# A change to a kernel

A Trainium2 kernel in Tile. Each change is traced through the code before it is run; then its result is given, and at the end why.

## The inputs

From the reference program:

~~~python
D_MODEL = 1024
BATCH = 1
SEQ = 1024
DEPTH = 1
RW_HEADS = 8
RW_HEAD_DIM = 64
RW_DIM = RW_HEADS * RW_HEAD_DIM
RW_DECAY_LORA = 64
RW_A_LORA = 64
RW_GATE_LORA = 128
RW_SIZES = (RW_DIM, RW_DIM, RW_DIM, RW_DECAY_LORA, RW_A_LORA, RW_GATE_LORA)
RW_COLS = 3 * RW_DIM + RW_DECAY_LORA + RW_A_LORA + RW_GATE_LORA
RW_GN_EPS = 64e-5
DSA_HEADS = 8
DSA_LATENT = 128
DSA_Q_DIM = DSA_HEADS * DSA_LATENT
IDX_HEADS = 4
IDX_DIM = 64
TOPK_MAX = 256
Q_BLOCK = 128
REL_BUCKETS = 32
REL_MAX_DIST = 128
IN_SIZES = (RW_COLS, DSA_Q_DIM, DSA_LATENT, IDX_HEADS * IDX_DIM, IDX_DIM, IDX_HEADS, D_MODEL, D_MODEL)
IN_COLS = RW_COLS + DSA_Q_DIM + DSA_LATENT + IDX_HEADS * IDX_DIM + IDX_DIM + IDX_HEADS + 2 * D_MODEL
PEER_HEADS = 8
PEER_N_KEYS = 128
PEER_N_EXPERTS = PEER_N_KEYS * PEER_N_KEYS
PEER_KEY_DIM = 128
PEER_HALF = PEER_KEY_DIM // 2
PEER_TOPK = 16
PEER_CHUNK = 128
LN_EPS = 1e-5
DEEPNORM_ALPHA = (2.0 * DEPTH) ** 0.25
DEEPNORM_BETA = (8.0 * DEPTH) ** -0.25
~~~

The reference program's inputs, by name, type and shape:

~~~text
x: float32 [1, 1024, 1024]
c: float32 [1, 1024]
w_ada: float32 [1, 1024, 6144]
b_ada: float32 [1, 6144]
w_in: float32 [1, 1024, 5316]
rw_mu: float32 [1, 1792]
rw_w0: float32 [1, 512]
rw_w2: float32 [1, 64, 512]
rw_a0: float32 [1, 512]
rw_a2: float32 [1, 64, 512]
rw_g2: float32 [1, 128, 512]
rw_k_k: float32 [1, 512]
rw_k_a: float32 [1, 512]
rw_r_k: float32 [1, 8, 64]
rw_gn_g: float32 [1, 512]
rw_gn_b: float32 [1, 512]
dsa_kv_g: float32 [1, 128]
idx_k_g: float32 [1, 64]
idx_k_b: float32 [1, 64]
rel_bias: float32 [32, 8]
w_br_a: float32 [1, 512, 1024]
w_br_b: float32 [1, 1024, 1024]
w_out: float32 [1, 1024, 1024]
ln1_g: float32 [1, 1024]
ln1_b: float32 [1, 1024]
peer_wq: float32 [1, 1024, 1024]
peer_keys: float32 [1, 8, 2, 128, 64]
peer_u: float32 [1, 16384, 1024]
peer_v: float32 [1, 16384, 1024]
ln2_g: float32 [1, 1024]
ln2_b: float32 [1, 1024]
~~~

## The kernel

This version passes the check below. Parts that the changes do not touch are left out, as marked.

~~~python
import math
from contextlib import ExitStack, nullcontext
import numpy as np
import concourse.bass as bass
import concourse.tile as tile
from concourse import mybir
F32 = mybir.dt.float32
F32R = mybir.dt.float32r
BF = mybir.dt.bfloat16
I32 = mybir.dt.int32
U32 = mybir.dt.uint32
AF = mybir.ActivationFunctionType
OP = mybir.AluOpType
AX = mybir.AxisListType
PSUM = bass.MemoryType.PSUM
# ... lines 16 to 20 left out
GB = 3
RB = 2
WB = 3
EXTRA = 10
ALB = 2
AB = 12
LAG = 4
EARLY = 128
M1 = 3
J0 = 4
JF = 0
TAIL = 0
REUSE = "tile"
ONV = (2, 7)
MODV = 6
MIDDLE = 300
MWB = 3
PA = 2
SQ = 6
# ... lines 40 to 46 stand in the diff
NG = 3
TD = NG * 128
DN = 1024 - TD
CUT = 384
PAIRS = 3
BIG = 1.0e30
NEG = -3.0e38
# ... lines 54 to 58 left out
_COLS = {}
def _t5_bucket(n):
    n = np.maximum(n, 0)
    nf = np.maximum(n, 1).astype(np.float32)
    large = 16 + (np.log(nf / np.float32(16)) / np.float32(math.log(128 / 16)) * np.float32(16)).astype(np.int32)
    return np.where(n < 16, n, np.minimum(large, 31))
def _consts():
    parts, at = [], 0
    def add(name, m):
        nonlocal at
        m = np.asarray(m, np.float32)
        full = np.zeros((128, m.shape[1]), np.float32)
        full[: m.shape[0]] = m
        parts.append(full)
        _COLS[name] = (at, m.shape[1])
        at += m.shape[1]
    r = np.arange(128)
# ... lines 76 to 81 left out
    add("smask", np.where(t < 64, (s % 64) < (t % 64), (s % 64) <= (t % 64)))
    t64 = np.arange(64)[None, :]
# ... lines 84 to 86 left out
        add(f"lev{l}", (s6 // (2 * m) == t64 // (2 * m)) & (s6 % (2 * m) < m) & (t64 % (2 * m) >= m))
    add("id64", s % 64 == t64)
    add("blk", same)
    add("cen", np.eye(128) - same / 64.0)
    exp = np.zeros((8, 4, 128))
    for p in range(4):
# ... lines 93 to 104 stand in the diff
    more[:, 1024:1152] = np.eye(128)
    more[:, 1152:1280] = t
# ... lines 107 to 112 stand in the diff
PC = {}
def _pc():
    at = 0
    for name, n in (("mu", 14), ("a0", 4), ("kk", 4), ("ka", 4), ("rk", 4), ("gng", 4), ("gnb", 4),
                    ("cT", 8), ("bada", 48), ("ln1g", 8), ("ln1b", 8)):
        PC[name] = (at, n)
        at += n
    return at
NPC = _pc()
RW = {"kvg": (0, 128), "ikg": (128, 64), "ikb": (192, 64),
      "ln1g": (256, 1024), "ln1b": (1280, 1024), "ln2g": (2304, 1024), "ln2b": (3328, 1024),
      "bada": (4352, 6144), "gng": (10496, 512)}
def layout(i):
    f = lambda n: np.asarray(i[n], dtype=np.float32)
    cc = np.ascontiguousarray
# ... lines 128 to 137 left out
    def coltiles(m):
        return cc(np.stack([ktile(m[:, j:j + 128]) for j in range(0, m.shape[1], 128)]))
# ... lines 140 to 143 left out
    out["wz"] = np.concatenate([coltiles(m) for m in (rw, q, ga, gb)])
    out["wkvx"] = ktile(np.concatenate([kv, ki, wi, np.zeros((1024, 60), np.float32), qi], 1))
# ... lines 146 to 152 left out
    out["pc"] = cc(np.concatenate(cols, 1))
    out["rows"] = cc(np.concatenate([f("dsa_kv_g")[0], f("idx_k_g")[0], f("idx_k_b")[0],
# ... lines 155 to 175 left out
def body(tc, a, out, dbg=None, ntiles=8, mark=lambda s: None):
# ... lines 177 to 181 left out
    gp = pool("gp", 1)
# ... lines 183 to 185 left out
    stg = p1.enter_context(tc.tile_pool(reuse_waits=REUSE, name="stg", bufs=2))
    cst = p1.enter_context(tc.tile_pool(reuse_waits=REUSE, name="cst", bufs=1))
    def pacc():
        return banks[0].tile([128, 512], F32, name="acc", bufs=2)
# ... lines 190 to 195 left out
    mm = nc.tensor.matmul
    V, A, G = nc.vector, nc.scalar, nc.gpsimd
    copy = lambda o, i, **k: A.activation(o, i, AF.Copy, **k)
    pc = cst.tile([128, NPC], F32, name="pc")
    nc.sync.dma_start(pc, a["pc"])
    def col(name, j=0, n=1):
        at, _ = PC[name]
# ... lines 203 to 218 left out
    def mod_slice(k, t, sd):
        pm = prw()
        parts = 9 - MODV
        acc = sd.tile([128, parts, 256], F32, name="macc", bufs=2)
# ... lines 223 to 234 left out
    def mod_rest(mp):
# ... lines 236 to 241 left out
        for g in range(4):
            accs[g] = mp.tile([128, 1024], F32, name="macc", bufs=2)
            for n in range(2):
                part = accs[g][:, n * 512:n * 512 + 512]
                for k in range(0, 8, 2):
                    wt = mp.tile([128, 2, 512], F32, name="mw", bufs=MWB)
                    at = (2 + g) * 1024 + n * 512
# ... lines 249 to 254 left out
                yield
# ... lines 256 to 260 left out
        yield
# ... lines 262 to 268 left out
        nc.tensor.transpose(pm[0:24, 0:128], modc[:, 24:48], ident)
        nc.tensor.transpose(pm[0:16, 128:256], aln, ident)
        rows = mp.tile([128, 256], F32, name="mrows")
        copy(rows[0:24, 0:128], pm[0:24, 0:128])
        copy(rows[0:16, 128:256], pm[0:16, 128:256])
        nc.sync.dma_start(modD[0:24], rows[0:24, 0:128])
        nc.sync.dma_start(modD[24:40], rows[0:16, 128:256])
        yield
    modD = tc.dram_tile([40, 128], F32, name="modD")
    def mod_row(dst, n):
        src = modD[8 * n:8 * n + 8, :].rearrange("a b -> (a b)")[None, :]
        nc.sync.dma_start(dst, src.to_broadcast([128, 1024]))
    C = cst.tile([128, NC_COLS], F32, name="C")
    def con(name, lo=0, hi=None, part=slice(0, 128)):
        at, n = _COLS[name]
        return C[part, at + lo: at + (n if hi is None else hi)]
    def rowb(dst, name, parts=128):
        at, n = RW[name]
        nc.sync.dma_start(dst, a["rows"][0:1, at:at + n].to_broadcast([parts, n]))
    ident, iota = (base.tile([128, 128], F32, name=n) for n in ("ident", "iota"))
    ranks = base.tile([128, 3, 16], BF, name="ranks")
    eps_ln = base.tile([128, 1], F32, name="eps_ln")
    omu = cst.tile([128, 14], F32, name="omu")
    ha0, oka = (cst.tile([128, 4], F32, name=n) for n in ("ha0", "oka"))
    aln = cst.tile([128, 16], F32, name="aln")
    pre_b = cst.tile([128, 640], BF, name="pre_b")
# ... lines 295 to 300 stand in the diff
        nc.sync.dma_start(ident, a["more"][:, 1024:1152])
        nc.sync.dma_start(C, a["consts"])
        V.memset(eps_ln, LN_EPS)
        V.memset(eps_gn, GN_EPS)
        V.tensor_copy(ident_b, ident)
        V.tensor_scalar(omu, col("mu", 0, 14), -1.0, 1.0, op0=OP.mult, op1=OP.add)
# ... lines 307 to 309 left out
        nc.sync.dma_start(ind8.rearrange("p a b -> p (a b)"), a["more"][:, 1328:1360])
        V.memset(pre_b, 1.0)
        pre = stg.tile([128, 512], F32, name="zs")
        nc.sync.dma_start(pre[:, 0:128], a["more"][:, 0:128])
        V.tensor_copy(pre_b[:, 0:128], pre[:, 0:128])
        nc.sync.dma_start(iota, a["more"][:, 1152:1280])
        rowb(gnx.rearrange("p a b -> p (a b)"), "gng", 8)
        V.tensor_tensor(gnx, gnx, spread(), op=OP.mult)
        more = stg.tile([128, 512], F32, name="zs")
# ... lines 319 to 327 stand in the diff
        pb = ptp()
# ... lines 329 to 341 stand in the diff
    wix = cst.tile([128, 8, 4], F32, name="wix")
    carry = cst.tile([128, 14], F32, name="carry")
    V.memset(carry, 0.0)
    ST = cst.tile([128, 4, 64], F32, name="ST")
    V.memset(ST, 0.0)
    def split_w(src, n):
        parts = []
        for c in range(0, n, 512):
            raw = wts.tile([128, 512], F32, name="wraw")
            nc.sync.dma_start(raw, src[:, c:c + 512])
            hi = wts.tile([128, 512], F32R, name="whi", bufs=3)
            lo = wts.tile([128, 512], F32R, name="wlo", bufs=3)
            copy(hi, raw)
            G.tensor_tensor(lo, raw, hi.bitcast(F32), op=OP.subtract)
# ... lines 356 to 367 left out
    gaD, gbD, qD, qiD, yaD, ybD, mbD, sgD, rwD, bvD, glD = ({} for _ in range(11))
    for H in range(2):
        rwD[H] = tc.dram_tile([4 // NP, 5, NP, 128, 512], F32, name=f"rwD{H}")
        bvD[H] = tc.dram_tile([4, 128, 512], F32, name=f"bvD{H}")
        glD[H] = tc.dram_tile([128, 512], F32, name=f"glD{H}")
        sgD[H] = tc.dram_tile([4, 128, 512], F32, name=f"sgD{H}")
        qD[H] = tc.dram_tile([8, 128, 512], F32, name=f"qD{H}")
        qiD[H] = tc.dram_tile([2, 2, 128, 512], F32R, name=f"qiD{H}")
        gaD[H] = tc.dram_tile([8, 128, 512], F32, name=f"gaD{H}")
        gbD[H] = tc.dram_tile([8, 128, 512], F32, name=f"gbD{H}")
        mbD[H] = tc.dram_tile([8, 128, 512], F32, name=f"mbD{H}")
        yaD[H] = tc.dram_tile([4, 128, 512], F32, name=f"yaD{H}")
        ybD[H] = tc.dram_tile([8, 128, 512], F32, name=f"ybD{H}")
    xaD = [tc.dram_tile([128, 1024], F32, name=f"xaD{i}") for i in range(NG)]
    h2D = [tc.dram_tile([128, 1024], F32, name=f"h2D{i}") for i in range(NG)]
    xaT = tc.dram_tile([128, 8, DN], F32, name="xaT")
    def split_act(hi, lo, src):
        ins = copy(hi, src)
        return ins, V.tensor_tensor(lo, src, hi.bitcast(F32), op=OP.subtract)
    def tanh_half(dst, src, bias=0.0):
        A.activation(dst, src, AF.Tanh, scale=0.5, bias=bias)
        G.tensor_scalar(dst, dst, 0.5, 0.5, op0=OP.mult, op1=OP.add)
    def h_slice(H, k, hi, lo, xt=None):
# ... lines 391 to 394 left out
    def kv_index(H, act_of, zp, after=lambda: None):
# ... lines 396 to 426 left out
        A.activation(sm, sm, AF.Sqrt, bias=eps_ln)
# ... lines 428 to 446 left out
    def zphase1(H, hh, zp, side, pace):
# ... lines 448 to 476 left out
        for p in range(4):
            pl = pacc()
# ... lines 479 to 490 left out
            pl = pacc()
# ... lines 492 to 525 left out
    def zphase2(H, act, js, side=iter(())):
        for j in js:
# ... lines 528 to 531 left out
            if j < 22:
                A.activation(zs, pt, AF.Copy, scale=-(128 ** -0.5))
                dst = qD[H][j - 14]
            else:
                A.activation(zs, pt, AF.Tanh, scale=0.5)
                dst = (gaD if j < 30 else gbD)[H][(j - 22) % 8]
            nc.sync.dma_start(dst, zs)
    anchors = [[], [], []]
    def rwkv(i, hf, rp, yp, ys):
        H, tt = divmod(i, 4)
# ... lines 542 to 565 left out
        pr = rp.tile([128, U, 3, 64], F32, name="pr")
# ... lines 567 to 584 left out
        at, x, m, qq = bb, r, kp, kk
# ... lines 586 to 591 left out
        V.tensor_tensor(w, at, lev(0), op=OP.mult)
# ... lines 593 to 620 left out
        bt = ed[:, 0:2 * W].rearrange("p (e a b) -> p e a b", e=2, a=U)
# ... lines 622 to 674 left out
    def staggered(gens, lag):
        live, n = [], 0
        while gens or live:
            if gens and n % lag == 0:
                live.append(gens.pop(0))
            live = [g for g in live if next(g, live) is not live]
            n += 1
    def rwkv_out(i, y, rp):
        H, tt = divmod(i, 4)
# ... lines 684 to 700 left out
        r2 = rp.tile([128, 768], F32, name="pr")[0:8, 0:128]
# ... lines 702 to 704 left out
        px, pg = prw(), prw()
# ... lines 706 to 709 left out
        V.tensor_tensor(yf, yf, px, op=OP.mult)
        G.tensor_tensor(yf, yf, bv, op=OP.add)
        V.tensor_tensor(yf, yf, pg, op=OP.mult)
# ... lines 713 to 715 left out
    def indexer(tiles, masks, work):
        nt = len(tiles)
        sco = {}
        for i in tiles:
# ... lines 720 to 723 left out
            for j in range(2):
                qi = work("qi").rearrange("p (n e b) -> p n e b", n=2, e=2)
                src = qiD[H][j, :, :, tt * 128:tt * 128 + 128].rearrange("n (e p) b -> p (n e) b", e=2)
# ... lines 727 to 742 left out
            V.tensor_tensor(s_[:, i * 128:n], s_[:, i * 128:n], con("caus_neg"), op=OP.add)
# ... lines 744 to 794 left out
        yield
        for u, i in enumerate(tiles):
# ... lines 797 to 801 left out
            for k0 in range(0, i + 1, 4):
                kn = min(4, i + 1 - k0)
                tp = ptp(BF)
                for k in range(kn):
                    nc.tensor.transpose(tp[:, k * 128:(k + 1) * 128], eq[:, (k0 + k) * 128:(k0 + k + 1) * 128], ident_b)
                copy(et[:, k0:k0 + kn, :].rearrange("p a b -> p (a b)"), tp[:, 0:kn * 128])
            se = work("se")
            for c0 in range(0, n, 512):
                wd = min(512, n - c0)
                pp = ptp()
                last = (c0 + wd) // 128 - 1
                for k in range(last + 1):
                    lo = max(0, k * 128 - c0)
                    r0 = 0 if k * 128 >= c0 else 128
                    mm(pp[:, lo:wd], lhsT=et[:, k, :], rhs=pre_b[:, r0:r0 + wd - lo], start=k == 0, stop=k == last)
                V.scalar_tensor_tensor(se[:, c0:c0 + wd], pp[:, :wd], need[:, u:u + 1], eq[:, c0:c0 + wd],
                                       op0=OP.is_le, op1=OP.mult)
            V.scalar_tensor_tensor(s_[:, :n], s_[:, :n], tf[:, u:u + 1], se[:, :n], op0=OP.is_le, op1=OP.subtract)
            copy(s_[:, :n], s_[:, :n], scale=BIG)
            yield i
    def attn(i, h, ap, mask):
# ... lines 823 to 829 stand in the diff
        pt = ap.tile([128, 512 * (H + 1)], F32, name="p", bufs=3)
        first = 3.0e38
        for c0 in range(0, n, 512):
            wd = min(512, n - c0)
            pl = ptp()
            bt = [k for k in (i - 1, i) if k >= 0 and c0 <= k * 128 < c0 + wd]
# ... lines 836 to 842 stand in the diff
                                   op1=OP.min, scale=1.0, scalar=first, accum_out=sm[:, j:j + 1])
            first = sm[:, j:j + 1]
        A.activation(pt[:, :n], pt[:, :n], AF.Exp, scale=-1.0, bias=first, accum_out=sm[:, 2:3])
        V.reciprocal(sm[:, 3:4], sm[:, 2:3])
        copy(pt[:, :n], pt[:, :n], scale=sm[:, 3:4])
        yield
        pTs = []
        for k0 in range(0, i + 1, 4):
            kn = min(4, i + 1 - k0)
            tp = ptp()
            for k in range(kn):
                nc.tensor.transpose(tp[:, k * 128:(k + 1) * 128], pt[:, (k0 + k) * 128:(k0 + k + 1) * 128], ident)
            pT = ap.tile([128, 512], F32, name="pT", bufs=2)
            copy(pT[:, :kn * 128], tp[:, :kn * 128])
            pTs.append(pT)
        py = pacc()
# ... lines 859 to 862 left out
        copy(yb, py[:, 0:128])
        nc.sync.dma_start(ybD[H][h, :, tt * 128:tt * 128 + 128], yb)
    def load_split(dst, src, n):
        for k in range(n):
            st = stg.tile([128, 512], F32, name="xt")
            nc.sync.dma_start(st, src[k])
            split_act(dst[:, 0, k, :], dst[:, 1, k, :], st)
    def merge_b(H, bz, rest):
        yb = bz.tile([128, 2, 8, 512], F32R, name="big")
        load_split(yb, ybD[H], 8)
        for d in range(8):
# ... lines 874 to 880 left out
            next(rest, None)
        for _ in rest:
            pass
    def merge(H, y, bz, mp, side, ties):
# ... lines 885 to 893 left out
        for d in range(8):
# ... lines 895 to 899 left out
            gt = stg.tile([128, 512], F32, name="zs")
            nc.sync.dma_start(gt, gaD[H][d])
            V.scalar_tensor_tensor(gt, gt, 1.0, pt, op0=OP.add, op1=OP.mult)
            ins = V.tensor_tensor(gt, gt, mb, op=OP.add)
            if H:
                anchors[2].append(ins)
# ... lines 906 to 912 stand in the diff
            w = split_w(a["wout"][d], 1024)
            pt = pacc()
            proj(pt, w, (mg[:, 0], mg[:, 1]), 8)
            xt = stg.tile([128, 512], F32, name="xt")
            nc.sync.dma_start(xt, a["xT"][:, d, t0:t0 + 512])
            copy(xt, xt, scale=ALPHA)
            if d == SQ:
                A.activation(mp.tile([128, 1], F32, name="sqrt"), eps_ln, AF.Sqrt)
# ... lines 921 to 927 stand in the diff
        if H == 0:
            for _ in side:
                pass
            for j, n in enumerate((3, 4, 1, 0)):
                mod_row(rows[j], n)
        for _ in ties:
            pass
        xns = []
        for tt in range(4):
            pl = [pacc(), pacc()] if tt == PA else [prw(), prw()]
            for d in range(8):
                nc.tensor.transpose(pl[d // 4][:, d % 4 * 128:(d % 4 + 1) * 128], vt[:, d, tt * 128:tt * 128 + 128], ident)
            xn = mp.tile([128, 1024], F32, name="xn", bufs=4)
            xns.append(xn)
            layernorm(xn, pl, mp)
            for n in range(2):
                pl = ptp()
                for d in range(4):
                    nc.tensor.transpose(pl[:, d * 128:(d + 1) * 128], xn[:, (4 * n + d) * 128:(4 * n + d + 1) * 128], ident)
                copy(hl[:, 4 * n:4 * n + 4, tt * 128:tt * 128 + 128], pl.rearrange("p (a b) -> p a b", a=4))
        c0 = min(512, max(0, TD - t0))
        dst = slice(t0 + c0 - TD, t0 + 512 - TD)
        for d in range(8):
# ... lines 951 to 954 left out
            split_act(h2T[:, 0, d, :], h2T[:, 1, d, :], h2)
        if c0 < 512:
            for n in range(2):
                G.dma_start(h2TD[:, n, :, dst], h2T[:, n, :, c0:])
        for tt, xn in enumerate(xns[:max(0, NG - 4 * H)]):
            i = H * 4 + tt
            for n, to in enumerate((xaD[i], h2D[i])):
                o = mp.tile([128, 1024], F32, name="xo", bufs=XOB)
                V.tensor_tensor(o, xn, rows[2 * n], op=OP.mult)
                G.tensor_tensor(o, o, rows[2 * n + 1], op=OP.add)
                nc.sync.dma_start(to, o)
        for h in range(8):
            w = split_w(a["wq"][h], 1024)
            pt = pacc()
            proj(pt, w, (h2T[:, 0], h2T[:, 1]), 8)
# ... lines 970 to 975 stand in the diff
            nc.sync.dma_start(xaT[:, d, dst], xa[:, c0:])
    def layernorm(dst, src, mp):
        st = mp.tile([128, 16], F32, name="lnst", bufs=2)
        for n in range(2):
            V.bn_stats(st[:, 6 * n:6 * n + 6], src[n])
        V.bn_aggr(st[:, 12:14], st[:, 0:12])
        A.activation(st[:, 14:15], st[:, 13:14], AF.Sqrt, bias=eps_ln)
        V.reciprocal(st[:, 14:15], st[:, 14:15])
        V.scalar_tensor_tensor(st[:, 15:16], st[:, 12:13], -1.0, st[:, 14:15], op0=OP.mult, op1=OP.mult)
        for n in range(2):
            A.activation(dst[:, n * 512:(n + 1) * 512], src[n], AF.Identity, scale=st[:, 14:15], bias=st[:, 15:16])
    def retrieve(i, keysT, tp_, then):
        v16 = tp_.tile([128, 16, 16], F32, name="v16")
        i16 = tp_.tile([128, 16, 16], U32, name="i16")
        for h2_ in range(4):
            qT = tp_.tile([128, 2, 128], F32, name="qT", bufs=2)
# ... lines 992 to 997 left out
            sc = tp_.tile([128, 4, 128], F32, name="sc", bufs=2)
            for e in range(2):
                copy(sc[:, e:4:2, :], pts[e][:, 0:2, :])
            if "s" in dbg:
                nc.sync.dma_start(dbg["s"][i * 128:(i + 1) * 128, 4 * h2_:4 * h2_ + 4, :], sc)
            s2 = tp_.tile([128, 4, 128], F32, name="s2")
# ... lines 1004 to 1006 left out
            for g, j in js:
                V.match_replace(out=s2[:, g, :], in_to_replace=v16[:, j, 0:8], in_values=sc[:, g, :], imm_value=NEG)
# ... lines 1009 to 1014 left out
            yield
        cand = tp_.tile([128, 8, NCAND], F32, name="cand")
        at = 0
        for a0 in range(8):
            nb = ROWS_B[a0]
            V.tensor_tensor(cand[:, :, at:at + nb], v16[:, 1:16:2, 0:nb],
                            v16[:, 0:16:2, a0:a0 + 1].to_broadcast([128, 8, nb]), op=OP.add)
            at += nb
        V.tensor_tensor(cand[:, :, at:at + 8], v16[:, 0:16:2, 8:16], v16[:, 1:16:2, 0:1].to_broadcast([128, 8, 8]),
                        op=OP.add)
        fb = tp_.tile([128, 16, 16], BF, name="fb")
        V.tensor_copy(fb, i16)
        df = tp_.tile([128, 16, 16], BF, name="df")
        V.tensor_copy(df[:, :, 0:1], fb[:, :, 0:1])
        V.tensor_tensor(df[:, :, 1:16], fb[:, :, 1:16], fb[:, :, 0:15], op=OP.subtract)
        tv = tp_.tile([128, 8, 16], F32, name="tv")
        pos = tp_.tile([128, 8, 16], U32, name="pos16")
        s2 = tp_.tile([128, 8, NCAND], F32, name="s2c")
        for h in range(8):
            V.max(out=tv[:, h, 0:8], in_=cand[:, h, :])
        for h in range(8):
            V.match_replace(out=s2[:, h, :], in_to_replace=tv[:, h, 0:8], in_values=cand[:, h, :], imm_value=NEG)
# ... lines 1037 to 1042 left out
        yield
        posb = tp_.tile([128, 128], BF, name="posb")
        V.tensor_copy(posb, pos.rearrange("p a b -> p (a b)"))
        wide = lambda name: tp_.tile([128, 64, 16], BF, name=name)
        def ranks_up_to(src, n):
            x = wide("wx")
            copy(x, src[:, :, None].to_broadcast([128, 64, 16]))
            ge = wide("ge")
            V.tensor_tensor(ge, x, ranks[:, n:n + 1, :].to_broadcast([128, 64, 16]), op=OP.is_ge)
            return ge
        def weighted(ge, wt, dst):
# ... lines 1054 to 1064 stand in the diff
        for u in range(2):
            sl = slice(64 * u, 64 * u + 64)
            first, second = (df[:, 8 * u + n:8 * u + 8:2, None, :].to_broadcast([128, 4, 16, 16]) for n in range(2))
            ge = ranks_up_to(posb[:, sl], 0)
            weighted(ge, first, i1[:, sl])
            weighted(ge, ranks[:, 1:2, None, :].to_broadcast([128, 4, 16, 16]), start[:, sl])
            V.tensor_tensor(posb[:, sl], posb[:, sl], start[:, sl], op=OP.subtract)
            weighted(ranks_up_to(posb[:, sl], 2), second, i2[:, sl])
        gates = tp_.tile([128, 128], F32, name="gates")
        gv = gates.rearrange("p (a b) -> p a b", a=8)
        V.tensor_tensor(gv, tv, tv[:, :, 0:1].to_broadcast([128, 8, 16]), op=OP.subtract)
        A.activation(gates, gates, AF.Exp)
        gs = tp_.tile([128, 8], F32, name="gs")
        V.tensor_reduce(gs, gv, axis=AX.X, op=OP.add)
        V.reciprocal(gs, gs)
        V.tensor_tensor(gv, gv, gs[:, :, None].to_broadcast([128, 8, 16]), op=OP.mult)
        if i < NG:
            ef = i1
            V.scalar_tensor_tensor(ef, i1, 128.0, i2, op0=OP.mult, op1=OP.add)
            idx = tp_.tile([128, 128], U32, name="idx")
# ... lines 1085 to 1090 left out
        then(i, (i1, i2, gates))
        yield
    def by_slot(found, dst):
        i1, i2, gates = found
        tp = ptp()
        for n, src in enumerate((i2, gates, i1)):
            nc.tensor.transpose(tp[:, n * 128:(n + 1) * 128], src, ident)
        copy(dst[:, 0:2, :].rearrange("p a b -> p (a b)"), tp[:, 0:256])
        copy(first_keys(dst), tp[:, 256:384])
    first_keys = lambda slots: slots[:, 2, 0:64].bitcast(BF)
    def gate_table(i, slots, sl, du, st, keys8):
        k1 = first_keys(slots)
        for b in range(16):
            s_ = st[:, b // 4 % 2]
            room = du.tile([128, 20, 128], F32, name="gt", bufs=2)
            oh2, oh1 = room[:, 0:8], room[:, 8:16]
            hot = room[:, 16:20].rearrange("p a b -> p (a b)").bitcast(BF).rearrange("p (a b) -> p a b", b=8)
            V.tensor_tensor(hot, keys8, k1[:, None, b * 8:b * 8 + 8].to_broadcast([128, 128, 8]), op=OP.is_equal)
            V.tensor_tensor(oh2, iota[:, None, :].to_broadcast([128, 8, 128]),
# ... lines 1110 to 1127 left out
        G.tensor_tensor(lo, raw, hi.bitcast(F32), op=OP.subtract)
        return hi, lo
    def mm3(pt, wh, wl, ah, al, k, last):
        mm(pt, lhsT=wh, rhs=ah, start=k == 0, stop=False)
        mm(pt, lhsT=wh, rhs=al, start=False, stop=False)
        mm(pt, lhsT=wl, rhs=ah, start=False, stop=last)
    HALVES = [slice(0, DN // 2), slice(DN // 2, DN)]
    def mm6(pts, wh, wl, ah, al, k, last, halves=HALVES):
# ... lines 1136 to 1139 left out
        for n, h in enumerate(halves):
            mm(pts[n], lhsT=wl, rhs=ah[:, h], start=False, stop=last)
    def dots_u(i1, du, h2T, bufs):
        uh, ul = split2(du, a["ut"][i1])
        pt = ppair(bufs)[:, :, 0:DN // 2]
        pts = [pt[:, n, :] for n in range(2)]
        for k in range(8):
            ks = slice(k * 128, k * 128 + 128)
            mm6(pts, uh[:, ks], ul[:, ks], h2T[:, 0, k, :], h2T[:, 1, k, :], k, k == 7)
        return pt
    by_half = lambda t: t.rearrange("p (h b) -> p h b", h=2)
    def dense_u(i1, du, dv, h2T, act, gt):
        t = dv.tile([128, 2, DN], F32R, name="A", bufs=AB)
        hi, lo = t[:, 0, :], t[:, 1, :]
        if i1 in ahead:
            al = dv.tile([128, DN], F32, name="al", bufs=ALB)
            nc.sync.dma_start(al, dotD[ahead[i1]])
            pt = ppair(PAIRS)[:, :, 0:DN // 2]
            A.activation(pt, by_half(al), AF.Gelu)
        else:
            pt = dots_u(i1, du, h2T, PAIRS)
            A.activation(pt, pt, AF.Gelu)
        pt4 = pt.rearrange("p h (a b) -> p h a b", b=32)
        V.tensor_tensor(pt4, pt4, gt[:, :, i1 % 4, :].rearrange("p (h a) b -> p h a b", h=2), op=OP.mult)
        copy(by_half(hi), pt)
        V.tensor_tensor(by_half(lo), pt, by_half(hi.bitcast(F32)), op=OP.subtract)
        act[i1] = (hi, lo)
    def dense_v(g, d, du, act, yacc, halves=HALVES):
        vh, vl = split2(du, a["vt"][g, d])
# ... lines 1169 to 1174 left out
        src, dst = pts[0], yacc[:, d, halves[0]]
        if len(halves) == 2:
            src, dst = pt[:, :, 0:DN // 2], by_half(yacc[:, d, :])
        V.scalar_tensor_tensor(dst, src, modc[:, 40 + d:41 + d], dst, op0=OP.mult, op1=OP.add)
    def grow(bufs=GB):
        return gp.tile([128, 1024], F32, name="g", bufs=bufs)
    def behind(row):
        for (lo, hi), at in zip(((ROW0, ROW1), (ROW1, EARLY)), anchors[1:]):
# ... lines 1183 to 1193 stand in the diff
        h2 = gp.tile([128, 1024], F32, name="gh2")
        nc.sync.dma_start(h2, h2D[i])
        if i > 0:
            hp = pg.tile([128, 1024], F32, name="pg")
            copy(hp, h2)
            h2 = hp
        dots = gp.tile([128, 128], F32, name="dots")
        for n in range(4):
            half = slice(64 * (n % 2), 64 * (n % 2) + 64)
            if n == 2:
                acc = pg.tile([128, 1024], F32, name="pg")
            for k in range(half.start, half.stop):
# ... lines 1206 to 1212 stand in the diff
                    if n < 2:
                        V.scalar_tensor_tensor(u, u, 1.0, h2, op0=OP.mult, op1=OP.mult, accum_out=dots[:, k:k + 1])
                    elif k == 0:
# ... lines 1216 to 1221 stand in the diff
        return acc
    def out_rows(r0, n, v, dst, g, b, st, spread=False):
        p = slice(0, n)
        for h in range(2):
            V.bn_stats(st[p, 6 * h:6 * h + 6], v[h][p])
        V.bn_aggr(st[p, 12:14], st[p, 0:12])
        A.activation(st[p, 14:15], st[p, 13:14], AF.Sqrt, bias=eps_ln[p])
        V.reciprocal(st[p, 14:15], st[p, 14:15])
        if spread:
            V.scalar_tensor_tensor(st[p, 15:16], st[p, 12:13], -1.0, st[p, 14:15], op0=OP.mult, op1=OP.mult)
            for h in range(2):
                hs = slice(512 * h, 512 * h + 512)
                A.activation(dst[p, hs], v[h][p], AF.Identity, scale=st[p, 14:15], bias=st[p, 15:16])
                V.tensor_tensor(dst[p, hs], dst[p, hs], g[p, hs], op=OP.mult)
                G.tensor_tensor(dst[p, hs], dst[p, hs], b[p, hs], op=OP.add)
        else:
            V.tensor_scalar(st[p, 15:16], st[p, 12:13], -1.0, None, op0=OP.mult)
            for h in range(2):
                hs = slice(512 * h, 512 * h + 512)
# ... lines 1241 to 1255 stand in the diff
        out_rows(i * 128, 128, (y2[:, 0:512], y2[:, 512:1024]), y2, g, b, gp.tile([128, 16], F32, name="lnst"), last)
    def fin_rows(du):
        ln, dst = (du.tile([128, 2, 1024], F32, name="gt", bufs=2) for _ in range(2))
        rowb(ln[:, 0], "ln2g")
        rowb(ln[:, 1], "ln2b")
        return ln[:, 0], ln[:, 1], dst
    def fin1(c0, c1, rows, dv, yacc):
        mark("fin1")
        for c in range(c0, c1, 128):
# ... lines 1265 to 1267 left out
            for d in range(8):
                nc.tensor.transpose(v[d // 4][0:n, d % 4 * 128:(d % 4 + 1) * 128], yacc[:, d, c:c + n], ident)
            out_rows(TD + c, n, v, rows[2][:, c // 128 % 2], *rows[0:2],
                     dv.tile([128, 16], F32, name="lnst", bufs=2), True)
    def retrieve_all(tiles, tk, then=lambda i, found: None):
        keysT = tk.tile([128, 8, 128], F32, name="keysT")
        nc.sync.dma_start(keysT, a["keysT"].rearrange("p (h n) -> p h n", h=8))
        for i in tiles:
            yield from retrieve(i, keysT, tk, then)
    slots = {}
    def by_slots(i, f):
        if i >= NG:
            slots[i] = tk.tile([128, 3, 128], F32, name="slots", bufs=2)
            by_slot(f, slots[i])
    qTD = [tc.dram_tile([128, 8, 512], F32, name=f"qTD{i}") for i in range(2)]
    h2TD = tc.dram_tile([128, 2, 8, DN], F32R, name="h2TD")
    gtD = tc.dram_tile([DN // 32, 128, 128, 32], F32, name="gtD")
    ahead = [i1 for i1 in range(128) if i1 % 8 < (J0 + (i1 // 8 % 16 < EXTRA) if i1 >= 8 else JF)]
    ahead = {i1: n for n, i1 in enumerate(ahead)}
    dotD = tc.dram_tile([len(ahead), 128, DN], F32, name="dotD")
    maskD = [tc.dram_tile([128, 1024], BF, name=f"maskD{i}") for i in range(4)]
    idxD = [tc.dram_tile([128, 128], U32, name=f"idxD{i}") for i in range(8)]
    gateD = [tc.dram_tile([128, 128], F32, name=f"gateD{i}") for i in range(8)]
    def tie_steps(index1, masks1):
        for i in index1:
            m1 = stg.tile([128, 512], F32, name="zs").bitcast(BF)[:, 0:128 * (i + 1)]
            copy(m1, masks1[i][:, 0:128 * (i + 1)])
            nc.sync.dma_start(maskD[i - 4][:, 0:128 * (i + 1)], m1)
            yield
    for H in range(2):
# ... lines 1298 to 1300 left out
        with tc.tile_pool(reuse_waits=REUSE, name=f"at{H}", bufs=1) as ap:
            masks = {i: ap.tile([128, 128 * (i + 1)], BF if H else F32, name=f"mask{i % 4}") for i in tiles}
            hh = big.tile([128, 2, 8, 512], F32R, name="big")
            act = (hh[:, 0], hh[:, 1])
            def work0(name):
                if name in ("scr", "scr2", "eq", "se"):
                    return ap.tile([128, 1024], BF, name="p", bufs=3)
                if name == "et":
                    return ap.tile([128, 1024], BF, name="pT", bufs=2)
# ... lines 1310 to 1313 left out
                return ap.tile([128, 256], F32, name="bias", bufs=2)
            with tc.tile_pool(reuse_waits=REUSE, name=f"zp{H}", bufs=1) as zp, tc.tile_pool(reuse_waits=REUSE, name=f"sd{H}", bufs=1) as sd:
                mark(f"z1_{H}")
                if H == 0:
                    def slice0(k):
                        mod_slice(k, mod_load(k, sd), sd)
                        h_slice(0, k, hh[:, 0, k, :], hh[:, 1, k, :])
                        return hh[:, 0, k, :], hh[:, 1, k, :]
# ... lines 1322 to 1328 stand in the diff
                    next(index0)
                    side = iter(())
                else:
                    for i in tiles:
                        nc.sync.dma_start(masks[i], maskD[i - 4][:, 0:128 * (i + 1)])
                    side = retrieve_all(range(1), sd)
                    for _ in range(6):
                        next(side, None)
                    for k in range(8):
                        h_slice(1, k, hh[:, 0, k, :], hh[:, 1, k, :])
# ... lines 1339 to 1345 stand in the diff
                        xt = sd.tile([128, 8, 256], F32, name="wada", bufs=3)[:, 0:2].rearrange("p a b -> p (a b)")
                        h_slice(1, k, hl_[:, 0], hl_[:, 1], xt)
                        return hl_[:, 0], hl_[:, 1]
                    kv_index(1, slice1, zp, norm)
                    acc1 = gp.tile([128, 1024], F32, name="gacc")
                    masks1 = {i: acc1 if i == 4 else grow() for i in range(4, 8)}
                    w1 = gp.tile([128, 2048], BF, name="gh2")
                    sm1 = gp.tile([128, 128], F32, name="dots")
                    flip1 = iter(range(99))
                    def work1(name):
                        if name == "rl":
                            n = next(flip1) % 2 * 1024
# ... lines 1358 to 1360 left out
                        if name == "se":
                            return stg.tile([128, 512], F32, name="zs").bitcast(BF)
                        return sm1 if name == "sm" else w1[:, 0:1024] if name in ("scr", "eq") else w1[:, 1024:2048]
                    index1 = indexer(range(4, 8), masks1, work1)
                    next(index1)
                    for _ in index0:
                        pass
                else:
                    norm()
                mark(f"z2a_{H}")
                zphase2(H, act, range(14, 22), side)
                for _ in side:
                    pass
            with tc.tile_pool(reuse_waits=REUSE, name=f"rw{H}", bufs=RWB) as rp, \
                    tc.tile_pool(reuse_waits=REUSE, name=f"md{H}", bufs=1) as md:
                mark(f"rwkv{H}")
                ys = {}
                staggered([rwkv(i, hf, rp, big, ys) for i in tiles for hf in range(4 // NP)], LAG)
                mark(f"attn{H}")
                heads = [attn(i, h, ap, masks[i]) for i in tiles for h in range(8)]
                for n in range(34):
                    for g in heads[n:n + 1] + heads[max(0, n - 2):max(0, n - 1)]:
                        next(g, None)
# ... lines 1384 to 1386 left out
                if H == 0:
                    mark("idx1")
                    next(index1)
                mark(f"merge{H}")
                merge_b(H, big, iter(()))
                if H == 0:
                    mark("idx1")
                    ties = tie_steps(index1, masks1)
                    for _ in range(TIES):
                        next(ties)
# ... lines 1397 to 1399 left out
        if H == 1:
            tkp = tc.tile_pool(reuse_waits=REUSE, name="tk", bufs=1, side="right")
            tk = tkp.__enter__()
        with tc.tile_pool(reuse_waits=REUSE, name=f"mg{H}", bufs=1) as mp:
            if H == 0:
                side = mod_rest(mp)
            else:
                side = retrieve_all(range(1, M1), tk, by_slots)
            mark(f"merge{H}")
            merge(H, ys[4 * H + 3], big, mp, side, ties if H == 0 else iter(()))
            for _ in side:
                pass
        bz.close()
    p1.close()
    if dbg and ntiles == 0:
        es.close()
        return
# ... lines 1417 to 1424 stand in the diff
                tc.tile_pool(reuse_waits=REUSE, name="ps2", bufs=2, space=PSUM) as banks[0]:
            st = sl.tile([128, 2, 128, 32], F32, name="st")
            keys8 = sl.tile([128, 128, 8], BF, name="keys8")
            copy(keys8, iota[:, :, None].to_broadcast([128, 128, 8]))
            found = {}
            def table(i, f=None):
                if f:
                    by_slots(i, f)
                found[i] = gate_table(i, slots[i], sl, du, st, keys8)
# ... lines 1434 to 1453 stand in the diff
                tc.tile_pool(reuse_waits=REUSE, name="ps3", bufs=PAIRS, space=PSUM) as banks[0]:
            yacc = dv.tile([128, 8, DN], F32, name="yacc")
            gts = {}
            def gate_rows(i1):
                gts[i1 // 4] = du.tile([128, DN // 32, 4, 32], F32, name="gt", bufs=2)
                nc.sync.dma_start(gts[i1 // 4], gtD[:, :, i1 // 4 * 4:i1 // 4 * 4 + 4, :].rearrange("a p b c -> p a b c"))
            for g in range(16):
                first = range(g * 8, g * 8 + 8)
                if g == 0:
                    first = sorted(first, key=lambda i1: (i1 in ahead, i1))
                for j, i1 in enumerate(first):
                    if i1 // 4 not in gts:
                        gate_rows(i1)
                    dense_u(i1, du, dv, h2T, act, gts[i1 // 4])
                    if g == 0 and j == 3:
                        nc.sync.dma_start(yacc, xaT)
                    if g > 0 and j < 4:
                        dense_v(g - 1, 2 * j, du, act, yacc)
                        dense_v(g - 1, 2 * j + 1, du, act, yacc)
            ln = fin_rows(du)
            for c0, c1 in ((0, CUT), (CUT, DN)):
                for d in range(8):
# ... lines 1476 to 1483 stand in the diff
    import concourse.bacc as _bacc
    from concourse.bass_utils import run_bass_kernel_spmd as _run
    nc = _bacc.Bacc("TRN2", target_bir_lowering=False, num_devices=1)
    arrays, args = {}, {}
    for name, arr in layout(inputs).items():
        arr = np.ascontiguousarray(arr)
# ... lines 1490 to 1497 left out
~~~

## The check

Each version is built for the chip and then run in the instruction-level simulator with its race detector on. The run must end, and the outputs must be finite and agree with the reference within bounds. A version can fail by a data race, a semaphore race, a deadlock, NaN or inf, wrong values, a read of memory that it has not written, or a refusal by the build. The simulator fills memory that was never written with NaN and refuses most reads of bytes that still belong to an earlier tile. Tile gives a tile its slot at its first write; tiles of one tag take their slots in the order in which the code first writes them, while other ready work may be reordered; a deadlock over slots is found when the kernel is built.

## Change 1, to the kernel above

~~~diff
--- before.py
+++ after.py
@@ -40,7 +40,7 @@
 XOB = 2
 QIB = 2
 GM = 1
-QS = 1
+GX = 3
 TIES = 3
 ROW0 = 8
 ROW1 = 128
@@ -93,12 +93,11 @@
         for i in range(128):
             exp[2 * p + i // 64, p, i] = 1
     add("caus_neg", np.where(t <= s, 0.0, NEG))
-    add("caus_big", np.where(t <= s, 0.0, BIG))
     x = np.arange(384)
     b = _t5_bucket(255 - x)
     oh = (np.arange(32)[:, None] == b[None, :]) * 1.0
     oh[31] -= 1.0
-    more = np.zeros((128, 128 + 384 + 512 + 256 + 48 + 32), np.float32)
+    more = np.zeros((128, 128 + 384 + 512 + 256 + 48 + 32 + 128), np.float32)
     more[:, :128] = s <= t
     more[:32, 128:512] = -oh
     more[:8, 512:1024] = exp.reshape(8, 512)
@@ -107,6 +106,7 @@
     st = np.concatenate([[0], np.cumsum(ROWS_B)[:-1]])
     more[:, 1280:1328] = np.concatenate([st, np.diff(st, prepend=0), np.arange(16)])[None]
     more[:, 1328:1360] = exp.transpose(2, 1, 0).reshape(128, 32)
+    more[:, 1360:1488] = np.eye(128)[::-1]
     return np.concatenate(parts, 1), more
 CONSTS, MORE = _consts()
 NC_COLS = CONSTS.shape[1]
@@ -295,6 +295,7 @@
     ind8 = cst.tile([128, 4, 8], F32, name="ind8")
     gnx = cst.tile([8, 4, 128], F32, name="gnx")
     g2 = cst.tile([128, 512], F32, name="g2")
+    back = cst.tile([128, 128], F32, name="back")
     ident_b = cst.tile([128, 128], BF, name="ident_b")
     eps_gn = cst.tile([128, 1], F32, name="eps_gn")
     def constants():
@@ -319,9 +320,9 @@
         nc.sync.dma_start(more[:, 128:176], a["more"][:, 1280:1328])
         V.tensor_copy(ranks.rearrange("p a b -> p (a b)"), more[:, 128:176])
         nc.sync.dma_start(g2, a["lora"][:, 1024:1536])
-    biasT = tc.dram_tile([4, 128, 2, 256], F32, name="biasT")
-    def bias_tiles(tile_):
-        biasd = tc.dram_tile([8, 128, 384], F32, name="biasd")
+        nc.sync.dma_start(back, a["more"][:, 1360:1488])
+    biasV = tc.dram_tile([8, 384], F32, name="biasV")
+    def bias_rows(tile_):
         oh = tile_()
         nc.sync.dma_start(oh[0:32, 384:392], a["relb"])
         nc.sync.dma_start(oh[0:32, 0:384], a["more"][0:32, 128:512])
@@ -329,13 +330,7 @@
         mm(pb[0:8, 0:384], lhsT=oh[0:32, 384:392], rhs=oh[0:32, 0:384], start=True, stop=True)
         bvec = tile_()
         copy(bvec[0:8, 0:384], pb[0:8, 0:384])
-        nc.sync.dma_start(biasd, bvec[0:8, None, 0:384].to_broadcast([8, 128, 384]))
-        for h in range(8):
-            src = bass.AP(tensor=biasd.tensor, offset=biasd.offset + h * 128 * 384 + 127,
-                          ap=[[383, 128], [1, 256]])
-            bt = tile_()
-            nc.sync.dma_start(bt[:, 0:256], src)
-            nc.sync.dma_start(biasT[h // 2, :, h % 2, :], bt[:, 0:256])
+        nc.sync.dma_start(biasV, bvec[0:8, 0:384])
     ckv = cst.tile([128, 8, 128], F32, name="ckv")
     ckvT = cst.tile([128, T], F32, name="ckvT")
     kidT = cst.tile([128, T], F32R, name="kidT")
@@ -823,7 +818,7 @@
         H, tt = divmod(i, 4)
         n = (i + 1) * 128
         bias = ap.tile([128, 256], F32, name="bias", bufs=2)
-        nc.sync.dma_start(bias, biasT[h // 2, :, h % 2, :])
+        nc.sync.dma_start(bias, bass.AP(tensor=biasV.tensor, offset=biasV.offset + h * 384, ap=[[1, 128], [1, 256]]))
         q = ap.tile([128, 128], F32, name="q", bufs=2)
         nc.sync.dma_start(q, qD[H][h, :, tt * 128:tt * 128 + 128])
         sm = ap.tile([128, 4], F32, name="asm", bufs=4)
@@ -836,7 +831,7 @@
             mm(pl[:, :wd], lhsT=q, rhs=ckvT[:, c0:c0 + wd], start=True, stop=not bt)
             for k in bt:
                 o = 0 if k == i - 1 else 128
-                mm(pl[:, k * 128 - c0:(k + 1) * 128 - c0], lhsT=ident, rhs=bias[:, o:o + 128], start=False,
+                mm(pl[:, k * 128 - c0:(k + 1) * 128 - c0], lhsT=back, rhs=bias[:, o:o + 128], start=False,
                    stop=k == bt[-1])
             j = c0 // 512
             V.tensor_tensor_reduce(out=pt[:, c0:c0 + wd], in0=pl[:, :wd], in1=mask[:, c0:c0 + wd], op0=OP.add,
@@ -906,7 +901,7 @@
             split_act(mg[:, 0, d, :], mg[:, 1, d, :], gt)
             if "merged" in dbg:
                 nc.sync.dma_start(dbg["merged"][d * 128:(d + 1) * 128, t0:t0 + 512], gt)
-            if H or d % QS == QS - 1:
+            if H == 0 or d % 2:
                 next(side, None)
         vt = mp.tile([128, 8, 512], F32, name="vt")
         for d in range(8):
@@ -921,7 +916,8 @@
             ins = V.scalar_tensor_tensor(vt[:, d, :], pt, modc[:, 16 + d:17 + d], xt, op0=OP.mult, op1=OP.add)
             if H:
                 anchors[2].append(ins)
-            next(side, None)
+            if H == 0 or d % 2:
+                next(side, None)
         h2T = big("Q")
         hl = bz.tile([128, 16, 512], F32, name="big")
         rows = [hl[:, 8 + 2 * j:10 + 2 * j, :].rearrange("p a b -> p (a b)") for j in range(4)]
@@ -970,6 +966,8 @@
             qt = stg.tile([128, 512], F32, name="zs")
             copy(qt, pt)
             nc.sync.dma_start(qTD[H][:, h, :], qt)
+            if H and h % 2 == 0:
+                next(side, None)
         for d in range(8 if c0 < 512 else 0):
             xa = stg.tile([128, 512], F32, name="xt")
             A.activation(xa[:, c0:], hl[:, d, c0:], AF.Identity, scale=aln[:, d:d + 1], bias=aln[:, 8 + d:9 + d])
@@ -1054,11 +1052,7 @@
             pr = wide("wp")
             V.tensor_tensor(pr.rearrange("p (a b) c -> p a b c", a=4), ge.rearrange("p (a b) c -> p a b c", a=4), wt,
                             op=OP.mult)
-            V.tensor_tensor(pr[:, :, 0:8], pr[:, :, 0:8], pr[:, :, 8:16], op=OP.add)
-            s4 = tp_.tile([128, 64, 8], F32, name="wx")
-            V.tensor_tensor(s4[:, :, 0:4], pr[:, :, 0:4], pr[:, :, 4:8], op=OP.add)
-            V.tensor_tensor(s4[:, :, 0:2], s4[:, :, 0:2], s4[:, :, 2:4], op=OP.add)
-            V.tensor_tensor(dst, s4[:, :, 0], s4[:, :, 1], op=OP.add)
+            V.tensor_reduce(dst, pr, axis=AX.X, op=OP.add)
         i1 = tp_.tile([128, 128], F32, name="i1")
         i2 = tp_.tile([128, 128], F32, name="i2")
         start = tp_.tile([128, 128], BF, name="start")
@@ -1183,11 +1177,22 @@
             if lo <= row < hi:
                 return tc.issue_after(at[(row - lo) * len(at) // (hi - lo)].ins)
         return nullcontext()
-    def peer_gather(i, du, dv, pg):
-        def index(at):
-            t = (gp if at < EARLY else du if at < MIDDLE else dv).tile([128, 128], U32, name="gidx")
+    def gather_all(at):
+        for i in range(NG):
+            acc = yield from peer_gather(i, at)
+            finish(i, acc, at)
+    def peer_gather(i, at):
+        pg = at["pg"]
+        def index(row):
+            t = (gp if row < EARLY else at["du"] if row < MIDDLE else at["dv"]).tile([128, 128], U32, name="gidx")
             nc.sync.dma_start(t, idxD[i])
             return t
+        def room(row):
+            if EARLY <= row < MIDDLE and row % (GB + GX) >= GB:
+                return at["sl"].tile([128, 1024], F32, name="gx", bufs=GX)
+            if row >= MIDDLE and row % (GB + GM) >= GB:
+                return at["dv"].tile([128, 1024], F32, name="g2", bufs=GM)
+            return grow()
         idx = None
         gates = gp.tile([128, 128], F32, name="ggate")
         nc.sync.dma_start(gates, gateD[i])
@@ -1206,7 +1211,7 @@
                 row = 64 * (4 * i + n) + k - half.start
                 if idx is None or row in (EARLY, MIDDLE):
                     idx = index(row)
-                u = grow() if row < MIDDLE or row % (GB + GM) < GB else dv.tile([128, 1024], F32, name="g2", bufs=GM)
+                u = room(row)
                 G.indirect_dma_start(out=u, out_offset=None, in_=a["u" if n < 2 else "v"],
                                      in_offset=bass.IndirectOffsetOnAxis(ap=idx[:, k:k + 1], axis=0))
                 with behind(row):
@@ -1216,6 +1221,7 @@
                         V.tensor_scalar(acc, u, dots[:, 0:1], None, op0=OP.mult)
                     else:
                         V.scalar_tensor_tensor(acc, u, dots[:, k:k + 1], acc, op0=OP.mult, op1=OP.add)
+                yield
             if n < 2:
                 A.activation(dots[:, half], dots[:, half], AF.Gelu)
                 V.tensor_tensor(dots[:, half], dots[:, half], gates[:, half], op=OP.mult)
@@ -1241,15 +1247,15 @@
                 V.scalar_tensor_tensor(dst[p, hs], v[h][p], st[p, 15:16], g[p, hs], op0=OP.add, op1=OP.mult)
             V.scalar_tensor_tensor(dst[p], dst[p], st[p, 14:15], b[p], op0=OP.mult, op1=OP.add)
         nc.sync.dma_start(out[r0:r0 + n, :], dst[p])
-    def finish(i, acc, dv, rows):
+    def finish(i, acc, at):
         last = i == NG - 1
-        row, xa = ((dv.tile([128, 2 * DN], F32, name="A", bufs=AB)[:, 0:1024] if last else grow()) for _ in range(2))
+        row, xa = ((at["dv"].tile([128, 2 * DN], F32, name="A", bufs=AB)[:, 0:1024] if last else grow()) for _ in range(2))
         mod_row(row, 2)
         y2 = gp.tile([128, 1024], F32, name="gacc")
         V.tensor_tensor(y2, acc, row, op=OP.mult)
         nc.sync.dma_start(xa, xaD[i])
         V.tensor_tensor(y2, y2, xa, op=OP.add)
-        g, b = rows[0:2] if last else (grow(), grow())
+        g, b = at["ln"][0:2] if last else (grow(), grow())
         if not last:
             rowb(g, "ln2g")
             rowb(b, "ln2b")
@@ -1322,7 +1328,7 @@
                     kv_index(0, slice0, zp, constants)
                     V.memset(masks[1][:, 0:128], 0.0)
                     for i in range(2):
-                        V.tensor_copy(masks[i][:, i * 128:], con("caus_big"))
+                        V.tensor_scalar(masks[i][:, i * 128:], con("caus_neg"), BIG / NEG, None, op0=OP.mult)
                     mark("idx0")
                     index0 = indexer([2, 3], masks, work0)
                     next(index0)
@@ -1339,7 +1345,7 @@
                 mark(f"z1_{H}b")
                 norm = zphase1(H, hh, zp, side, 1)
                 if H == 0:
-                    bias_tiles(lambda: sd.tile([128, 3, 256], F32, name="macc", bufs=2).rearrange("p a b -> p (a b)")[:, 0:512])
+                    bias_rows(lambda: sd.tile([128, 3, 256], F32, name="macc", bufs=2).rearrange("p a b -> p (a b)")[:, 0:512])
                     mark("idx1")
                     def slice1(k):
                         hl_ = zp.tile([128, 2, 512], F32R, name="kp", bufs=2)
@@ -1417,8 +1423,8 @@
     with tc.tile_pool(reuse_waits=REUSE, name="du", bufs=1) as du, \
             tc.tile_pool(reuse_waits=REUSE, name="pg", bufs=1, space=PSUM) as pg:
         h2T = du.tile([128, 2, 8, DN], F32R, name="h2T")
-        for n in range(2):
-            G.dma_start(h2T[:, n], h2TD[:, n])
+        for k in range(8):
+            G.dma_start(h2T[:, :, k], h2TD[:, :, k])
         act = {}
         mark("retr1")
         with tc.tile_pool(reuse_waits=REUSE, name="slots", bufs=1) as sl, \
@@ -1434,20 +1440,41 @@
             for i in slots:
                 table(i)
             side = retrieve_all(range(M1, 8), tk, table)
-            live = True
-            while live:
-                live = next(side, side) is not side
+            more = {"du": du, "sl": sl, "pg": pg}
+            rows = gather_all(more)
+            for _ in range(EARLY):
+                next(rows)
+            def dots_ahead():
+                for i1 in ahead:
+                    ds = sl.tile([128, DN], F32, name="ds", bufs=4)
+                    copy(by_half(ds), dots_u(i1, du, h2T, 2))
+                    nc.sync.dma_start(dotD[ahead[i1]], ds)
+                    yield
+            ahead_ = dots_ahead()
+            def beside(tables, dots, n):
                 for g in list(found.values()):
-                    for _ in range(3):
+                    for _ in range(tables):
                         next(g, None)
+                for _ in range(dots):
+                    next(ahead_, None)
+                for _ in range(n):
+                    next(rows)
+            steps = 6 * (8 - M1)
+            n = (MIDDLE - EARLY) // (steps + 6)
+            for k in range(steps):
+                next(side)
+                beside(3, 2, n)
+            for _ in side:
+                pass
+            for k in range(8):
+                beside(2, 1, n if k < 6 else 0)
+            for _ in range(MIDDLE - EARLY - n * (steps + 6)):
+                next(rows)
             for g in found.values():
                 for _ in g:
                     pass
-            mark("dots")
-            for i1 in ahead:
-                ds = sl.tile([128, DN], F32, name="ds", bufs=4)
-                copy(by_half(ds), dots_u(i1, du, h2T, 2))
-                nc.sync.dma_start(dotD[ahead[i1]], ds)
+            for _ in ahead_:
+                pass
         tkp.__exit__(None, None, None)
         mark("dense")
         with tc.tile_pool(reuse_waits=REUSE, name="dv", bufs=1) as dv, \
@@ -1476,8 +1503,9 @@
                     dense_v(15, d, du, act, yacc, (slice(c0, c1),))
                 fin1(c0, c1, ln, dv, yacc)
             mark("gather")
-            for i in range(NG):
-                finish(i, peer_gather(i, du, dv, pg), dv, ln)
+            more.update(dv=dv, ln=ln)
+            for _ in rows:
+                pass
     mark("end")
     es.close()
 def kernel(**inputs):
~~~

### Trace

1. Hunks in diff order.
 - `QS` is removed and `GX = 3` added.
 - `caus_big` leaves `C`. `more` grows to 1488 columns, with `np.eye(128)[::-1]` at 1360:1488.
 - `back` [128,128] F32 joins `cst`.
 - `biasT`/`biasd` become `biasV` [8,384]. `attn` reads it through a raw access pattern and uses `lhsT=back`.
 - `side` is stepped differently in `merge`.
 - `weighted` ends in one `V.tensor_reduce`, and `s4` is gone.
 - `gather_all`/`peer_gather` become generators, with `room` and tag `gx` in pool `slots`.
 - `finish` takes `at`.
 - The causal masks come from `caus_neg`.
 - `h2T` is loaded per k.
 - Retrieval, gate tables, dots and gather rows are interleaved.

2. Are the `more` columns right? 128+384+512+256+48+32+128 = 1488, so 1360:1488 is the last block. `back` is loaded in `constants()`, which is passed to `kv_index(0, slice0, zp, constants)` long before `attn`. `C` loses 512 bytes a partition and `back` adds 512.

3. Is the bias the same? The old source has offset 127 and step 383, so partition p, column x is bvec[127-p+x]. The new one has steps [1,128],[1,256], so bias[p,x] = bvec[p+x], largest index 127+255 = 382 < 384. With `lhsT=back`, out[m,n] = bias[127-m,n] = bvec[127-m+n]. At m=0 that starts at 127 and at m=127 it starts at 0, both equal to the old. For the second half, o=128 adds 128 to both. The selector is F32 with a single 1 per column, and `start=False` continues the group opened by the `ckvT` matmul. `biasV` is written by `nc.sync.dma_start(biasV, bvec[0:8, 0:384])` in H=0, before any head.

4. The masks: `V.tensor_scalar(..., con("caus_neg"), BIG / NEG, None, op0=OP.mult)`. NEG times BIG/NEG is about 1e30, and 0 times a negative is -0.0, harmless in an add. Finite. Printed lines have no other use of `caus_big`; the left-out lines cannot be searched.

5. Does the `side` stepping lose anything? For H=0 both conditions are true at every d, as with QS=1. For H=1, `retrieve_all(range(1, 3))` has two tiles. Each yields four times in the `h2_` loop, once after `cand` work and once at the end: 12. The steps given are 4 (odd d) + 4 (odd d) + 4 (even h) = 12, and `for _ in side` drains the rest. Tiles 1 and 2 belong to the first half, while this loop writes `qTD[1]`.

6. Gather counts. `gather_all` yields once per row. EARLY gives rows 0..127. `steps` = 6*5 = 30, n = 172//36 = 4, so 120 + 6*4 = 144, and the last loop adds 28: rows through 299. Row 300 is first asked for after `more.update(dv=dv, ln=ln)`, so `at["dv"]` exists. `next(side)` is called 30 times against 5*6 yields, so no StopIteration.

7. Does `finish(0)` run too early? Row 256 begins after it, inside the retrieval phase. `last` is False for i=0, so neither `at["dv"]` nor `at["ln"]` is evaluated. It takes four `g` tiles on three slots: `b` reuses the slot of `row`, whose only read, `V.tensor_tensor(y2, acc, row, ...)`, is earlier. `acc` in `pg` is read there before `hp` of i=1 takes that slot.

8. Index tiles. Row 0 uses `gp`; 128 and 256 use `du` (the second after every read of the first); 300 and 512 use `dv`. `idxD[0..2]` are written by retrievals finished in `merge`. `gx` rows are 128..299 with row%6 >= 3; the last is 299, consumed before pool `slots` closes.

9. Can five `slots` tiles on two buffers deadlock? Tile 3 is filled at k=5. `beside(3, ...)` advances its table 3 per step, so 18 by k=10. Tile 5 is filled at k=17, after 36 steps. Sixteen b trips fit if there is one yield per b; the yields stand in left-out lines, but the rate of 3 is unchanged. The end gives tile 7 3+16, then a full drain.

10. Dots: `ahead` has 9*5+6*4 = 69 entries; 60+8 are taken and the drain takes 1. Each step allocates its PSUM pair, multiplies, copies and stores without holding it across a yield. `dotD` is complete before `dense_u`.

11. Space in the interleaved phase, bytes a partition. `sl`: `st` 32768 + `keys8` 2048 + `ds` 10240 + `gx` 12288 = 57344. `tk` printed tiles come to about 31400, taking NCAND as 50. Sum about 88.7 thousand. The dense phase swaps these for `dv`: 20480+61440+5120+4096+512+128 = 91776, beside the same `du` and `gp`. The new phase stays below a phase that already fits, unless left-out lines hold more tiles.

12. `h2T[:, :, k]` and `h2TD[:, :, k]` are both [128,2,640]; eight loads cover all of it.

13. `V.tensor_reduce(dst, pr, axis=AX.X, op=OP.add)`: shapes [128,64,16] to [128,64] agree. What dtype is `dst`? For `i1` and `i2` it is F32. But `weighted(ge, ranks[...], start[:, sl])` has `start = tp_.tile([128, 128], BF, name="start")`. The values are small integers, exact in bf16, and the Trainium skill gives VectorE's compute as FP32 internal, so the number would be right. The form has changed, however. The old final line was an elementwise `V.tensor_tensor` on F32 partials; now an add reduction writes a bf16 output, which is what a builder check on low-precision accumulation looks at. The only other printed reduction, `V.tensor_reduce(gs, gv, ...)`, writes F32, and `accum_out` targets are F32. No printed line grants a permission; the head of `body` is left out, so one there cannot be excluded.

14. Weighing. Bias, masks, row counts, slot order and space close. The one open place is the add reduction into bf16 `start`, traced at the first `retrieve` and met while the kernel is built, before any simulation. The forecast is a refusal by the build there, with a pass as the main alternative if a permission stands in the unseen head of `body`.

Verdict before the run: the build refuses it (chance of passing: 42 in 100).

### Result

The version was refused by the build.

~~~text
ValueError: Not accumulating in float32! This might be a precision bug. Fix or silence `with nc.allow_low_precision(reason=...):`
  line 1342, in body: next(side, None)
  line 1282, in retrieve_all: yield from retrieve(i, keysT, tk, then)
  line 1064, in retrieve: weighted(ge, ranks[:, 1:2, None, :].to_broadcast([128, 4, 16, 16]), start[:, sl])
  line 1055, in weighted: V.tensor_reduce(dst, pr, axis=AX.X, op=OP.add)
~~~

## Trying a fix

Step 13 found this fault: in `weighted`, `V.tensor_reduce(dst, pr, axis=AX.X, op=OP.add)` at line 1055 gets `start[:, sl]`, declared BF, from line 1064. The first call, into F32 `i1`, passed. The sum needs an F32 target; `i2` is F32 and unused until `start` is dead.

~~~diff
--- before.py
+++ after.py
@@ -1056,5 +1056,4 @@
         i1 = tp_.tile([128, 128], F32, name="i1")
         i2 = tp_.tile([128, 128], F32, name="i2")
-        start = tp_.tile([128, 128], BF, name="start")
         for u in range(2):
             sl = slice(64 * u, 64 * u + 64)
@@ -1062,6 +1061,6 @@
             ge = ranks_up_to(posb[:, sl], 0)
             weighted(ge, first, i1[:, sl])
-            weighted(ge, ranks[:, 1:2, None, :].to_broadcast([128, 4, 16, 16]), start[:, sl])
-            V.tensor_tensor(posb[:, sl], posb[:, sl], start[:, sl], op=OP.subtract)
+            weighted(ge, ranks[:, 1:2, None, :].to_broadcast([128, 4, 16, 16]), i2[:, sl])
+            V.tensor_tensor(posb[:, sl], posb[:, sl], i2[:, sl], op=OP.subtract)
             weighted(ranks_up_to(posb[:, sl], 2), second, i2[:, sl])
         gates = tp_.tile([128, 128], F32, name="gates")
~~~

All three reductions in `weighted` now write F32. The subtraction reads each half of `i2` before the final reduction overwrites it, an order that Tile tracks, and its small integers stay exact. Dropping `start` frees 256 bytes a partition. A left-out use of `start` is unlikely. The larger risk is a fault hidden behind the early refusal: space or a slot deadlock in the interleaved retrieval and gather phase. A pass is moderately likely. Chance of passing: 69 in 100.

The patched version passed the check.

The run confirms the patch: with no `start`, the build passes and so does the simulated run, with no space or slot fault behind the refusal; the patched version was not run on a chip. It cures the fault for the check and keeps the single reduction, giving up nothing shown. "unused until `start` is dead" holds only per half: `i2[:, 0:64]` is final before `start[:, 64:128]` is written.

## Why change 1 failed

The builder's message gives the rule: an add reduction must accumulate in float32 or stand under `nc.allow_low_precision`.

The kernel before the change also has `start` as BF. What protected it was the form: every sum was an elementwise `V.tensor_tensor` add, whose output may be bf16. The first fold was written back into the bf16 `pr`, the next two into the F32 tile `s4`, and the last into `dst`.

On a chip. The build refuses this version, so no program exists and nothing reaches a chip.

The trace in hindsight. Step 13 decided it: it looked at the dtype of each `dst` and found `start` alone to be BF under the new reduce.

A false step. Step 8 says "`idxD[0..2]` are written by retrievals finished in `merge`". Tile 0 comes from `side = retrieve_all(range(1), sd)`, and the six `next(side, None)` calls that follow it reach all six of its printed yields; only tiles 1 and 2 are drained around `merge`. The order needed still holds, since tile 0 is earlier.

Step 7 is loose where it puts row 256 "inside the retrieval phase". The 30 steps end at row 247, so row 256 is asked for after `for _ in side`, in the third of the eight `beside(2, 1, ...)` calls. Its conclusion that `finish(0)` needs neither `at["dv"]` nor `at["ln"]` does not rest on that.

Step 9 rested on unseen yields in `gate_table`; the patched version built and ran without a deadlock. Steps 13 and 14 left open a permission in the unseen head of `body`; the refusal settles that none covered this line.

To carry over. When a chain of elementwise adds is folded into one `tensor_reduce` with add, check the dtype of the output tile at every call of the helper, since a bf16 target legal for the last elementwise add is refused for the reduction unless low precision is allowed.
